# A change to a kernel

A Trainium2 kernel in raw Bass. Each change is traced through the code before it is run; then its result is given, and at the end why.

## The inputs

From the reference program:

~~~python
D_MODEL = 1024
BATCH = 1
SEQ = 256
DEPTH = 2
N_EVEN = (DEPTH + 1) // 2
N_ODD = DEPTH // 2
EPS = 1e-6
ROPE_THETA = 10000.0
Q_BLOCK = 128
GDN_HEADS = 4
GDN_DK = 128
GDN_DV = 128
GDN_CONV = 4
GDN_CHUNK = 64
GDN_QK = GDN_HEADS * GDN_DK
GDN_V = GDN_HEADS * GDN_DV
GDN_CONV_CH = 2 * GDN_QK + GDN_V
MOBA_HEADS = 4
MOBA_DH = 128
MOBA_BLOCK = 256
MOBA_TOPK = 3
MOBA_W = MOBA_HEADS * MOBA_DH
HY_SIZES = (GDN_CONV_CH, GDN_V, GDN_HEADS, GDN_HEADS, MOBA_W, MOBA_W, MOBA_W)
HY_IN = sum(HY_SIZES)
HY_SPLITS = tuple(int(i) for i in np.cumsum(HY_SIZES)[:-1])
HY_OUT = GDN_V + MOBA_W
MLA_HEADS = 8
MLA_Q_RANK = 512
MLA_KV_RANK = 256
MLA_NOPE = 128
MLA_ROPE = 64
MLA_V = 128
MLA_IN = MLA_Q_RANK + MLA_KV_RANK + MLA_ROPE
PEER_HEADS = 8
PEER_NKEYS = 128
PEER_EXPERTS = PEER_NKEYS * PEER_NKEYS
PEER_DKEY = 256
PEER_TOPK = 16
PEER_TOK_CHUNK = 128
GRID_W = 64
HEAD_DIM = 64
ATT_Q_HEADS = 8
ATT_KV_HEADS = 2
ATT_Q_W = ATT_Q_HEADS * HEAD_DIM
HY_WIDTH = 512
HY_ORDER = 2
def setup_inputs(seed=0):
    out = dict(first_inputs(seed))
    for name, value in second_inputs(seed + 1).items():
        if name != "x":
            out[name + "_2"] = value
    return out
def setup_inputs(seed=0):
    import zlib
    import numpy as np
    out = dict(_drawn_inputs(seed))
    spreads = {}
    factors = {'norm_mix': 4.912,
     'norm_ffn': 3.372,
     'gdn_o_norm': 6.533,
     'mla_q_norm': 8.0,
     'mla_kv_norm': 8.0,
     'ln_mix_2': 3.016,
     'attn_qnorm_2': 8.0,
     'attn_knorm_2': 8.0,
     'hy_b1_2': 5.589,
     'hy_b2_2': 4.136,
     'hy_b3_2': 3.303,
     'hy_freq_2': 8.0,
     'gla_b_lr_2': 2.879,
     'gla_onorm_2': 6.891,
     'ln_x_2': 8.0,
     'ln_mem_2': 8.0,
     'x_qnorm_2': 8.0,
     'x_knorm_2': 8.0,
     'ln_mlp_2': 3.728}
    for name, (base, spread) in spreads.items():
        noise = np.random.default_rng([zlib.crc32(name.encode()), seed]).standard_normal(out[name].shape)
        drawn = base * np.exp(spread * noise) if base else spread * noise
        out[name] = jnp.asarray(drawn.astype(out[name].dtype))
    for name, factor in factors.items():
        out[name] = (out[name] * factor).astype(out[name].dtype)
    return out
~~~

## The kernel

This version passes the check below. Parts that the changes do not touch are left out, as marked.

~~~python
from contextlib import ExitStack
import concourse.bass as bass
from concourse import mybir
import numpy as np
F32 = mybir.dt.float32
F32R = mybir.dt.float32r
I32 = mybir.dt.int32
U32 = mybir.dt.uint32
ALU = mybir.AluOpType
ACT = mybir.ActivationFunctionType
AX = mybir.AxisListType.X
P = 128
T = 256
TM = T // P
D = 1024
DC = D // P
EPS = 1e-6
DEPTH = 2
NEG = -1e30
LOW = -3.0e38
GH, GC = 4, 64
# ... lines 22 to 28 left out
UV_RING, UV_W = 4, 2048
GRP = 4
def constant_tables():
# ... lines 32 to 60 left out
    tok = np.arange(T)
    where = np.stack([tok // 64, tok % 64], 0).astype(np.float32)
    row = i % 64
    ang = (where[row // 32] * f16[row % 16][:, None]).astype(np.float32)
    c["axcos"], c["axsin"] = np.cos(ang), np.sin(ang)
# ... lines 66 to 89 left out
CONST_COLS = dict(ident=P, ones=P, blk=P, upto=P, since=P, later=P, before=P, mlow=GC, mup=GC, upto_half=GC, ident_half=GC, rot128=P,
# ... lines 91 to 105 left out
def two_blocks(nc, a, upto=99):
    ctx = ExitStack()
    with ctx:
        S = Signals(nc, ctx)
        def sb(name, n, dt=F32):
            return ctx.enter_context(nc.sbuf_tensor(name, [P, n], dt))
        def two_views(name, n):
            with nc.sbuf_tensor(name, [P, n], F32) as plain:
                pass
            return plain, sb(name + "_split", n, F32R)
        ps = ctx.enter_context(nc.psum_tensor("ps", [P, 8, 512], F32))
        with nc.sbuf_tensor("big", [P, NKEY * T], F32) as big:
            pass
        ring_r = sb("ring_split", RING * RING_W, F32R)
# ... lines 120 to 135 stand in the diff
        def named(tensor, cols):
            out, o = {}, 0
            for k, n in cols.items():
                out[k] = tensor[:, o:o + n]
# ... lines 140 to 148 left out
        class Scratch:
            def __init__(self, expert_ring):
                self.at, self.more, self.end = 0, 0, UV_RING * UV_W if expert_ring else 0
            def get(self, n, dt=None):
# ... lines 153 to 155 left out
                else:
                    assert self.more + n <= self.end, (self.at, self.more, n)
                    v = uvr[:, self.more:self.more + n]
# ... lines 159 to 165 left out
        TE, VE, SE, GE, SP = nc.tensor, nc.vector, nc.scalar, nc.gpsimd, nc.sync
# ... lines 167 to 187 left out
        mm = TE.matmul
        before = {}
# ... lines 190 to 192 left out
        def plan(name, src, kc, n, rows=P, pieces=None):
            weights.append((name, src, kc, n, rows, pieces))
        def weights_in(i):
            return 16 * sum(len(w[5] or [0]) for w in weights[i % RING:i + 1:RING])
        def next_weight(name):
            i = use[0]
            assert weights[i][0] == name, (weights[i][0], name)
# ... lines 200 to 222 left out
            for i in list(weight_done):
                if weight_done[i] is None:
                    weight_done[i] = next(weight_done[j] for j in range(i + 1, use[0]) if weight_done[j])
# ... lines 226 to 232 stand in the diff
            if kc > DC:
                return [(slice(0, kc // 2), slice(0, n)), (slice(kc // 2, kc), slice(0, n))]
            if kc * n <= RING_W // 2:
                return [(slice(0, kc), slice(0, n))]
            return [(slice(0, kc), slice(0, n // 2)), (slice(0, kc), slice(n // 2, n))]
# ... lines 238 to 242 left out
        def high_part(p, like):
            return high_place[p % 2][:, 0:like.free_size()].rearrange("p (c n) -> p c n", c=like.shape[1])
        def next_piece(i, part):
# ... lines 246 to 248 left out
            w_low = piece(p, ring_r)
            return p, high_part(p, w_low), w_low
        def next_slot(name):
            i = use[0]
            assert weights[i][0] == name, (weights[i][0], name)
# ... lines 254 to 257 left out
        def split_steps(name, x_high, x_low, kc, ncols, pool, reader, first=None, arriving=None):
            c, b, left = 0, None, max(1, ncols // P)
            while c < left:
                i = next_slot(name)
                by_chunks = kc > DC
                for half, part in enumerate(slot_pieces(i)):
                    p, w_high, w_low = next_piece(i, part)
                    width = min(P, w_low.shape[2])
                    blocks = range(0, w_low.shape[2], P)
                    if first and c == 0 and list(w_low.shape[1:]) == [DC, 2 * P]:
                        b = acquire(pool)
                        def with_high(group):
                            TE.wait_ge(S["norm_high"], S.nth(TE, "norm_high"))
                            for k in group:
                                for n0 in blocks:
                                    out = ps[:, b, 2 * n0:2 * n0 + T]
                                    mm(out, w_high[:, k, n0:n0 + P], x_high[:, k, :], start=(k == 0 and n0 == 0),
                                       stop=False, skip_group_check=True)
                                    mm(out, w_low[:, k, n0:n0 + P], x_high[:, k, :], start=False, stop=False,
                                       skip_group_check=True)
                        def with_low(k0):
                            TE.wait_ge(S[first], S.nth(TE, first))
                            for k in (k0, k0 + 1):
                                for n0 in blocks:
                                    m = mm(ps[:, b, 2 * n0:2 * n0 + T], w_high[:, k, n0:n0 + P], x_low[:, k, :],
                                           start=False, stop=(k == DC - 1), skip_group_check=True)
# ... lines 284 to 290 left out
                        for k in range(0 if arriving else DC):
                            if k % 2 == 0:
                                TE.wait_ge(S[first], S.nth(TE, first))
                            for n0 in blocks:
                                m = three_passes(ps[:, b, 2 * n0:2 * n0 + T], w_high[:, k, n0:n0 + P],
                                    w_low[:, k, n0:n0 + P], x_high[:, k, :], x_low[:, k, :],
                                    start=(k == 0 and n0 == 0), stop=(k == DC - 1), skip_group_check=True)
# ... lines 298 to 300 left out
                    for n0 in blocks:
                        if c % 2 == 0 and not (by_chunks and half):
                            b = acquire(pool)
                        for kk in range(w_low.shape[1]):
# ... lines 305 to 309 left out
                            wh, wl = w_high[:, kk, n0:n0 + width], w_low[:, kk, n0:n0 + width]
# ... lines 311 to 322 left out
                    else:
                        assert c % 2 == 0 or c == left
# ... lines 325 to 328 left out
        def paired_steps(name, x_pairs, kc, ncols, pool, reader, first):
            for c in range(ncols // P):
                i = next_slot(name)
                b = acquire(pool)
                for half, part in enumerate(slot_pieces(i)):
                    p, w_high, w_low = next_piece(i, part)
                    for kk in range(kc // 2):
# ... lines 336 to 338 left out
                        mm(ps[:, b, :], w_high[:, kk, :], x_pairs[:, k, :, :], start=(k == 0), stop=False,
                           skip_group_check=True)
                        m = mm(ps[:, b, 0:T], w_low[:, kk, :], x_pairs[:, k, 0, :], start=False, stop=(k == kc - 1),
                               skip_group_check=True)
# ... lines 343 to 352 left out
        def split_tm_steps(name, x_high, x_low, ncols, pool, reader):
            c = 0
            while c < ncols:
                i = next_slot(name)
                for half, part in enumerate(slot_pieces(i)):
                    p, w_high, w_low = next_piece(i, part)
                    kc, n = w_low.shape[1], min(T, w_low.shape[2])
                    for n0 in range(0, w_low.shape[2], n):
                        b = acquire(pool)
                        cols = slice(n0, n0 + n)
                        for t in range(TM):
                            tok, out = slice(t * P, (t + 1) * P), ps[:, b, t * n:(t + 1) * n]
                            for k in range(kc):
                                mm(out, x_high[:, k, tok], w_high[:, k, cols], start=(k == 0), stop=False)
                                mm(out, x_high[:, k, tok], w_low[:, k, cols], start=False, stop=False)
                                m = mm(out, x_low[:, k, tok], w_high[:, k, cols], start=False, stop=(k == kc - 1))
# ... lines 369 to 371 left out
                    c += w_low.shape[2]
# ... lines 373 to 383 left out
        def split_high():
            p = split_at["high"]
            split_at["high"] += 1
# ... lines 387 to 391 left out
            SE.activation(high_part(p, w), w, ACT.Copy).then_inc(S["w_high"], 1)
        def split_low():
            p = split_at["low"]
            split_at["low"] += 1
            VE.wait_ge(S["w_high"], p + 1)
            w = piece(p, big)
            VE.tensor_tensor(piece(p, ring_r), w, high_part(p, w).bitcast(F32), ALU.subtract)\
                .then_inc(S["w_split"], 1)
        def split_x_act(src, x_high, ready=None, per=2):
            for c in range(0, src.shape[1], 2):
                if ready:
                    SE.wait_ge(S[ready], S.nth(SE, ready, per))
                SE.activation(x_high[:, c:c + 2, :], src[:, c:c + 2, :], ACT.Copy).then_inc(S["x_high"], 1)
        def split_x_dve(src, x_low, x_high):
            for c in range(0, src.shape[1], 2):
                VE.wait_ge(S["x_high"], S.nth(VE, "x_high"))
                VE.tensor_tensor(x_low[:, c:c + 2, :], src[:, c:c + 2, :], x_high[:, c:c + 2, :].bitcast(F32),
                                 ALU.subtract).then_inc(S["x_split"], 1)
# ... lines 410 to 426 left out
        def evict_act(dst, func=ACT.Copy, frees="act_freed", scale=1.0, n=1):
# ... lines 428 to 435 left out
        def pairs(m, lo=0, hi=None):
            hi = hi or m.shape[1]
            return [m[:, c:min(c + 2, hi), :] for c in range(lo, hi, 2)]
# ... lines 439 to 449 left out
        def norm_squares(src, sq):
            SE.activation(sq, src, ACT.Square).then_inc(S["squares"], 1)
            SE.wait_ge(S["squares"], S.nth(SE, "squares"))
        def norm_act(src, sq, rs, ngroups, mean):
            norm_squares(src, sq)
# ... lines 455 to 466 left out
        eps_col = small[:, 0:1]
# ... lines 468 to 477 left out
        def norm_begun_pe(sq):
            norm_bank.append(acquire("act"))
            for c in range(DC - 2):
                if c % 2 == 0:
                    TE.wait_ge(S["squares"], S.nth(TE, "squares"))
                mm(ps[:, norm_bank[0], 0:T], C["ones"], sq[:, c, :], start=(c == 0), stop=False, skip_group_check=True)
        def norm_ended_pe(sq):
            b = norm_bank.pop()
            TE.wait_ge(S["squares"], S.nth(TE, "squares"))
            for c in (DC - 2, DC - 1):
                m = mm(ps[:, b, 0:T], C["ones"], sq[:, c, :], start=False, stop=(c == DC - 1), skip_group_check=True)
# ... lines 489 to 512 left out
        def shifted_norm_dve(rs, scale, shift, x_low, x_high):
            norm_dve()
            for c in range(DC + 2):
# ... lines 516 to 518 left out
                if c >= 2:
# ... lines 520 to 523 left out
                    VE.scalar_tensor_tensor(out=x_low[:, u, :], in0=h[:, u, :], scalar=shift[:, u:u + 1],
                        in1=x_high[:, u, :].bitcast(F32), op0=ALU.add, op1=ALU.subtract).then_inc(S[signal], 1)
                    if u % 2 == 0:
                        VE.wait_ge(S[signal], S.nth(VE, signal))
        def norm_split_dve(rs, scale, x_low, x_high):
            norm_dve()
            for c in range(0, DC + 2, 2):
# ... lines 531 to 534 left out
                if c >= 2:
                    VE.wait_ge(S["norm_high"], S.nth(VE, "norm_high", 2 if c == 2 else 1))
                    VE.wait_ge(S["h_part"], S.nth(VE, "h_part", 2))
                    u = slice(c - 2, c)
                    VE.tensor_tensor(x_low[:, u, :], h[:, u, :], x_high[:, u, :].bitcast(F32), ALU.subtract)\
# ... lines 540 to 573 left out
        def x_complete(name="x_new"):
            VE.tensor_copy(small[:, 1:2], small[:, 0:1]).then_inc(S[name], 1)
# ... lines 576 to 624 left out
        def exps_act(i, p, st, scale, raw=None):
            SE.wait_ge(S["row_max"], S.nth(SE, "row_max"))
            for t in range(TM):
                signal = "exps" if t else "act_step"
                src = p[i % 2][:, t, :] if raw is None else raw[:, t, :]
                SE.activation(p[i % 2][:, t, :], src, ACT.Exp, scale=scale,
# ... lines 631 to 727 left out
        def plan_cols(name, w, lo, hi):
# ... lines 729 to 866 left out
        def mod_sp():
            mod = a["mod_w"][0].rearrange("(c p) n -> p c n", p=P)
            SP.wait_ge(S["roots_ready"], 2)
            for p in range(HMOD):
                if p >= LATE:
                    SP.wait_ge(S["mod_sum"], p - LATE + 1)
# ... lines 873 to 896 left out
        def mod_cols_act(seg):
            c = 16 + DC * seg
            SE.activation(modv[:, c:c + DC], take("act")[:, 0:DC], ACT.Copy).then_inc(S["mod_part"], 1)
            SE.wait_ge(S["mod_part"], S.nth(SE, "mod_part"))
        def mod_dve(L, lo, hi):
            VE.wait_ge(S["mod_part"], EARLY + (hi - lo) // 2)
# ... lines 903 to 931 left out
        def reduced_dve(dst, ang, shift, turns, name):
            VE.tensor_scalar(turns, ang, 1 / TWO_PI, shift / TWO_PI, ALU.mult, ALU.add).then_inc(S["dve_step"], 1)
            VE.wait_ge(S["dve_step"], S.nth(VE, "dve_step"))
            VE.tensor_scalar(turns, turns, MAGIC, MAGIC, ALU.add, ALU.subtract).then_inc(S["dve_step"], 1)
# ... lines 936 to 1046 left out
        def hybrid_pe():
# ... lines 1048 to 1089 left out
            for lhs, rhs, name in ((z.k, z.k, "kk_out"), (z.k, z.q, "kk_out")):
                b = acquire("dve")
                for n, m_, g in blocks:
                    for w, rows in enumerate(halves):
                        tok = slice(m_ * P + GC * w, m_ * P + GC * w + GC)
# ... lines 1095 to 1207 left out
        def hybrid_act():
# ... lines 1209 to 1222 left out
            def qkv_in(i):
                t = take("act").rearrange("p (c n) -> p c n", n=T)
                SE.activation(z.pad[:, 2 * i:2 * i + 2, 4:260], t, ACT.Copy).then_inc(S["act_step"], 1)
# ... lines 1226 to 1283 left out
            for r in range(ROUNDS):
                k = 1 if r == ROUNDS - 1 else 2
                got = [take("act") for _ in range(k)]
                for t, dst in zip(got, (z.N, z.NT)):
                    SE.activation(dst, t.rearrange("p (g n) -> p g n", g=8), ACT.Copy).then_inc(S["powers"], 1)
# ... lines 1289 to 1324 left out
        def hybrid_dve():
# ... lines 1326 to 1392 left out
            VE.tensor_tensor(split8(z.decT), t, lastdim(gcv[:, :, 0:4], GC), ALU.subtract).then_inc(S["gate_sums"], 1)
# ... lines 1394 to 1417 left out
            VE.tensor_copy(small[:, 1:2], small[:, 0:1]).then_inc(S["n_ready"], 1)
# ... lines 1419 to 1440 left out
            for r in range(ROUNDS):
                VE.tensor_tensor(z.inv, z.inv, tile8(), ALU.add).then_inc(S["inverse_part"], 1)
                VE.wait_ge(S["inverse_part"], S.nth(VE, "inverse_part"))
                VE.tensor_scalar(small[:, 2:3], small[:, 0:1], 1.0, None, ALU.mult).then_inc(S["inverse"], 1)
# ... lines 1445 to 1455 left out
            VE.tensor_scalar(small[:, 2:3], small[:, 0:1], 1.0, None, ALU.mult).then_inc(S["state_ready"], 1)
            VE.wait_ge(S["state_ready"], S.nth(VE, "state_ready"))
            def new_values(c):
                m_, r0 = c // 2, GC * (c % 2)
                rows = slice(r0, r0 + GC)
                t = take("dve").rearrange("p (h d) -> p h d", h=GH)
                VE.tensor_tensor(z.vnew[rows], z.u[rows, 4 * m_:4 * m_ + 4, :], t[rows],
                    ALU.subtract).then_inc(S["v_new"], 1)
                VE.wait_ge(S["v_new"], S.nth(VE, "v_new"))
            def next_state(c):
# ... lines 1466 to 1468 left out
                VE.tensor_scalar(small[:, 2:3], small[:, 0:1], 1.0, None, ALU.mult).then_inc(S["state_ready"], 1)
# ... lines 1470 to 1512 left out
        def latent_angles_dve(step):
# ... lines 1514 to 1521 left out
            if step == 0:
# ... lines 1523 to 1527 left out
                scalars(n, n, MAGIC, MAGIC, ALU.add, ALU.subtract)
# ... lines 1529 to 1531 left out
            elif step == 2:
                scalars(n, r, 1 / TWO_PI, 0.25, ALU.mult, ALU.add)
                scalars(n, n, MAGIC, MAGIC, ALU.add, ALU.subtract)
# ... lines 1535 to 1545 left out
        def tables_back_sp():
            SP.wait_ge(S["q_rotated"], 1)
            for name in ("axsin", "zpos"):
                lo = list(CONST_COLS).index(name)
                cols = slice(sum(list(CONST_COLS.values())[:lo]), sum(list(CONST_COLS.values())[:lo + 1]))
                SP.dma_start(consts[:, cols], a["consts"][:, cols]).then_inc(S["tables_back"], 16)
        def mla_places():
# ... lines 1553 to 1565 left out
            assert r.at <= SCR_N
            low = lambda lo, n: rest_r[:, lo * T:(lo + n) * T].rearrange("p (c n) -> p c n", n=T)
# ... lines 1568 to 1570 left out
        def mla_pe():
# ... lines 1572 to 1619 left out
            def values(i):
                TE.wait_ge(S["probs_turned"], turned[i])
                causal_values_pe(z.v, slice(i * P, (i + 1) * P), z.pt[i % 2])
# ... lines 1623 to 1686 left out
        def mla_dve():
# ... lines 1688 to 1720 left out
            def pair_low(g):
                pair = slice(2 * g, 2 * g + 2)
# ... lines 1723 to 1742 left out
        def peer_places():
# ... lines 1744 to 1759 left out
            assert tail[0] <= NKEY * T
            at = AFTER_EXPERTS
            z.chosen = []
            for _ in range(TM):
                z.chosen.append([g16(uvr[:, at + 128 * k:at + 128 * (k + 1)]) for k in range(3)])
                at += 384
# ... lines 1766 to 1776 stand in the diff
        NG = T // GRP
        EXPED, TURNED, GATED = 48, 52, 56
        h_kept = slice(256, 256 + DC * T)
        h_high = consts_r[:, h_kept]
        h_low_all = ht_r[:]
        parts_of = lambda v: v.rearrange("p (c n) -> p c n", n=T)
        hot_pair = [hot[:, k * 1024:(k + 1) * 1024].rearrange("p (w t n) -> p w t n", w=2, n=P) for k in range(HOTS)]
        prod_high = [hot_r[:, k * T:(k + 1) * T] for k in range(PRODUCTS)]
# ... lines 1785 to 1791 stand in the diff
        MOD_LAG = 4
# ... lines 1793 to 1804 stand in the diff
            return S[f"expert_in_{s}"], 16 * (per_layer * L + e // EXPERTS + 1)
        def three_passes(out, w_high, w_low, x_high, x_low, start, stop, **kw):
            mm(out, w_high, x_high, start=start, stop=False, **kw)
            mm(out, w_high, x_low, start=False, stop=False, **kw)
            return mm(out, w_low, x_high, start=False, stop=stop, **kw)
# ... lines 1810 to 1815 left out
        def peer_pe(L):
# ... lines 1817 to 1832 left out
                if b in freed_by:
                    TE.wait_ge(S[freed_by[b][0]], freed_by[b][1])
            base = u_base[L] = acquired["act"]
            def products(j):
# ... lines 1837 to 1843 stand in the diff
                                     h_low_all[:, t], start=(c == 0), stop=(c == DC - 1))
                m.then_inc(S["tile_for_act"], 1)
            def gates(n):
                TE.wait_ge(S["hot_ready"], NG * L + n + 1)
# ... lines 1848 to 1873 left out
            def outputs(m_):
                e = NKEY + m_
                TE.wait_ge(S["v_split"], NKEY * L + m_ + 1)
                TE.wait_ge(S["product_split"], NKEY * L + m_ + 1)
                p_high, p_low = prod_high[m_ % PRODUCTS], prod_low[m_ % PRODUCTS]
                for t in range(TM):
# ... lines 1880 to 1888 stand in the diff
                if L == DEPTH - 1 and m_ in NET_PE:
                    net_pe(0, NET_PE.index(m_))
                if L == 0 and m_ >= MOD_LAG and (m_ - MOD_LAG) % SEG == SEG - 1 and m_ - MOD_LAG < 7 * SEG:
                    seg = (m_ - MOD_LAG) // SEG
# ... lines 1893 to 1912 left out
        def peer_act(L):
# ... lines 1914 to 1918 left out
                evict_act([dst], frees="peer_q_in")
                if i + 2 < HP // 2:
                    split_high()
            def weight_high(e):
# ... lines 1923 to 1929 stand in the diff
            weight_high(2)
            base = taken["act"]
            def activations(j):
                SE.wait_ge(S["tile_for_act"], base + j + 1)
# ... lines 1934 to 1938 left out
            def scale_hot(n):
                SE.wait_ge(S["hot_raw"], NG * L + n + 1)
                for t in range(GRP):
                    v = hot_pair[n % HOTS][:, 1, t, :]
                    m = SE.activation(v, v, ACT.Copy, scale=by_token[:, 2, n * GRP + t:n * GRP + t + 1])
                m.then_inc(S["hot_ready"], 1)
            def product_high(m_):
                if m_ >= PRODUCTS:
                    SE.wait_ge(S["experts_used"], NKEY * L + m_ - PRODUCTS + 1)
                SE.activation(prod_high[m_ % PRODUCTS], chunks[:, m_, :], ACT.Copy).then_inc(S["product_high"], 1)
            ones = C["ones"].unsqueeze(1).to_broadcast([P, TM, P])
            for j in range(NKEY):
                activations(j)
                weight_high(j + HIGHS)
# ... lines 1953 to 1956 left out
                if j < PEER_TAIL - GATED:
                    SE.activation(chunks[:, GATED + j, :].rearrange("p (m n) -> p m n", m=TM), ones, ACT.Copy)\
# ... lines 1959 to 1968 left out
            for m_ in range(HIGHS, NKEY):
# ... lines 1970 to 1975 left out
                if L == DEPTH - 1 and m_ in NET_ACT:
# ... lines 1977 to 1980 left out
            for n in range(2):
                SE.activation(sums[:, n, :], ps[:, 4 + n, :], ACT.Copy).then_inc(S["sums_left"], 1)
        def top16(vals, val16, idx16, n):
            for r in range(2):
                o = slice(8 * r, 8 * r + 8)
# ... lines 1986 to 1995 left out
        def peer_dve(L):
# ... lines 1997 to 2001 left out
            VE.tensor_copy(small[:, 1:2], small[:, 0:1]).then_inc(S["expert_ring_free"], 1)
# ... lines 2003 to 2010 left out
            for t in range(TM):
# ... lines 2012 to 2039 left out
                VE.tensor_tensor(gate, z.top, z.top[:, :, 0:1].to_broadcast([P, PEER_H, 16]),
                    ALU.subtract).then_inc(S[signal], 1)
# ... lines 2042 to 2086 left out
            for b in range(4):
                signal = "sums_cleared" if b == 3 else "dve_step"
                VE.memset(ps[:, 4 + b, :], 0.0).then_inc(S[signal], 1)
                VE.wait_ge(S[signal], S.nth(VE, signal))
# ... lines 2091 to 2097 stand in the diff
                                 ALU.subtract).then_inc(S["product_split"], 1)
            for j in range(GATED + NG, NKEY):
                apply_gelu(j)
                if j >= NKEY - HIGHS:
                    v_low(j - NKEY + HIGHS)
            for m_ in range(HIGHS, NKEY):
# ... lines 2104 to 2106 left out
                if L == DEPTH - 1 and m_ in NET_DVE:
# ... lines 2108 to 2138 left out
            VE.tensor_copy(small[:, 1:2], small[:, 0:1]).then_inc(S["x_new"], 1)
            VE.wait_ge(S["x_new"], S.nth(VE, "x_new"))
        def peer_sp(L):
            uv = a["peer_uv"][L].rearrange("j p n -> p j n")
            mod = [a["mod_w"][k].rearrange("(c p) n -> p c n", p=P) for k in range(2)]
            SP.wait_ge(S["expert_ring_free"], S.nth(SP, "expert_ring_free"))
            def mod_in(p):
                if p >= 2:
                    SP.wait_ge(S["mod_sum"], HMOD + p - 1)
                k, seg = (1, p // DC) if p < 6 * DC else (0, 5)
                SP.dma_start(mod_piece[p % 2], mod[k][:, p % DC, seg * D:(seg + 1) * D])\
                    .then_inc(S[f"mod_in_{p % 2}"], 16)
            for e in range(NE):
                j = e - EXPERTS
                if 0 <= j < NKEY:
                    SP.wait_ge(S["tile_for_act"], u_base[L] + j + 1)
# ... lines 2155 to 2161 stand in the diff
                    SP.dma_start(consts[:, h_kept], a["consts"][:, h_kept]).then_inc(S["consts_back"], 16)
                    if L == 0:
                        mod_in(0)
                        mod_in(1)
                m_ = e - NKEY - EXPERTS - MOD_LAG
                if L == DEPTH - 1 and m_ + MOD_LAG == NET_LOAD:
                    SP.wait_ge(S["product_split"], NKEY * L + 3 * RING_W // T)
                    load_weight(net_slot[0])
                if L == 0 and m_ >= 0 and m_ % 2 == 0 and m_ // 2 + 2 < NMOD:
                    mod_in(m_ // 2 + 2)
            SP.wait_ge(S["product_split"], NKEY * L + 3 * RING_W // T)
# ... lines 2173 to 2179 stand in the diff
        def close_act():
            for c in range(0, DC, 2):
                SE.wait_ge(S["sums_read"], S.nth(SE, "sums_read"))
                SE.activation(zm.sq[:, c:c + 2, :], x[:, c:c + 2, :], ACT.Square).then_inc(S["squares"], 1)
# ... lines 2184 to 2186 left out
        def close_dve():
            block_norm_dve(zm.rs, V["final_norm"], out=x, name="dve_step")
            VE.tensor_copy(small[:, 1:2], small[:, 0:1]).then_inc(S["x_new"], 1)
            VE.wait_ge(S["x_new"], S.nth(VE, "x_new"))
        def load_weight(i):
            kc, n = weights[i][2:4]
            if i - RING >= 0 and i - RING in weight_done:
                SP.wait_ge(S[weight_done[i - RING][0]], weight_done[i - RING][1])
            if weights[i][5] is None:
                dst = ring_slot(i)[:, 0:kc * n].rearrange("p (c n) -> p c n", c=kc)
                SP.dma_start(dst, weights[i][1]).then_inc(S[f"weights_in_{i % RING}"], 16)
            else:
                for r0, nr, c0, nc_, part in weights[i][5]:
# ... lines 2200 to 2202 left out
                    SP.dma_start(dst, part).then_inc(S[f"weights_in_{i % RING}"], 16)
        def tables_sp():
            SP.wait_ge(S["experts_used"], NKEY * DEPTH)
            SP.dma_start(hyc, a["hyena_tables"]).then_inc(S["tables_in"], 16)
        def ones_sp():
            SP.dma_start(consts[:, 0:2 * P], a["consts"][:, 0:2 * P]).then_inc(S["ones_in"], 16)
        def x_sp():
            SP.dma_start(x, a["xT"].rearrange("(c p) n -> p c n", p=P)).then_inc(S["x_in"], 16)
        def inputs_sp():
            for dst, src in ((consts[:, 2 * P:], a["consts"][:, 2 * P:]),
# ... lines 2213 to 2215 left out
                SP.dma_start(dst, src).then_inc(S["inputs_in"], 16)
        def windows_sp():
            SP.wait_ge(S["mix_split"], 4)
            SP.dma_start(hyc[:, 2048:4096], a["hyena_tables"][:, 2048:4096]).then_inc(S["tables_in"], 16)
        hyc = uvr[:, 0:4096]
# ... lines 2221 to 2224 left out
        def second_places():
# ... lines 2226 to 2229 left out
            after_norm = (r.at, r.more)
            z.ya, z.yb, z.yc = r.mat(4), r.mat(4), r.mat(4)
            after_y = (r.at, r.more)
            z.F = r.get(4096).rearrange("p (o w k n) -> p o w k n", o=2, w=2, k=2)
# ... lines 2234 to 2240 stand in the diff
            z.fb, z.mags = [halves(row(0)), halves(row(1))], [halves(row(2)), halves(r.get(1024))]
            at = lambda lo, n: big[:, SCR + lo:SCR + lo + n]
            parts = lambda v: v.rearrange("p (c n) -> p c n", n=T)
            tokens = lambda v: v.rearrange("p (m n) -> p m n", m=TM)
# ... lines 2245 to 2253 left out
            z.u0, z.u12 = parts(at(u_at, 1024)), parts(uvr[:, 6144:8192])
            z.u = [z.u0[:, c, :] for c in range(4)] + [z.u12[:, c, :] for c in range(8)]
            z.go = parts(at(u_at + 1024, 1024))
            assert u_at + 2048 <= SCR_N
# ... lines 2258 to 2279 left out
            split_at_ = lambda lo, n: rest_r[:, lo:lo + n].rearrange("p (c n) -> p c n", n=T)
# ... lines 2281 to 2283 left out
            z.mn, z.mn_low = parts(uvr[:, 6144:8192]), parts(uvr_r[:, 6144:8192])
            z.mn_high, z.mem_rs = split_at_(SCR_N - 2048, 2048), z.rs6[:, 5:6, :]
            assert base + 7168 <= SCR_N - 2048
# ... lines 2287 to 2294 left out
            z.h_high = parts(uvr_r[:, 4096:4096 + DC * T])
            z.relu = [parts(uvr[:, 6144 + i * 512:6144 + (i + 1) * 512]) for i in range(2)]
            z.act = [parts(uvr[:, 7168 + i * 512:7168 + (i + 1) * 512]) for i in range(2)]
# ... lines 2298 to 2303 left out
        def open_dve():
            VE.tensor_copy(small[:, 1:2], small[:, 0:1]).then_inc(S["places_free"], 1)
# ... lines 2306 to 2310 left out
        def net_pe(L, k):
# ... lines 2312 to 2321 left out
            lhs, rhs = ((w[0:33, FT:FT + 64], C["zpos"][0:33, :]),
                        (w[0:64, FT + 64:FT + 128], z.h1[0:64, :]))[k]
# ... lines 2324 to 2326 left out
        def net_act(L, k):
# ... lines 2328 to 2330 left out
            SE.activation((z.h1, z.h2)[k][0:64, :], z.ang[0:64, :], ACT.Sin).then_inc(S["net_ready"], 1)
            SE.wait_ge(S["net_ready"], S.nth(SE, "net_ready"))
        def net_dve(L, k):
            z = z2
            if k == 0:
                VE.memset(z.h2[64:65, :], 1.0).then_inc(S["dve_step"], 1)
# ... lines 2337 to 2341 left out
            VE.tensor_scalar(z.net[0:64, :], ps[0:64, b, 0:T], V[("hy_b1", "hy_b2")[k]][0:64, L:L + 1],
                V["hy_freq"][0:64, 2 * L + k:2 * L + k + 1], ALU.add, ALU.mult).then_inc(S["net_out"], 1)
            VE.wait_ge(S["net_out"], S.nth(VE, "net_out"))
            reduced_dve(z.ang[0:64, :], z.net[0:64, :], 0.0, z.turns[0:64, :], "net_angles")
        def filter_pe(L):
# ... lines 2347 to 2349 left out
            for o in range(2):
                if o == 1:
                    block_norm_pe(z.sq)
                for t, n in ((0, 2 * o), (0, 2 * o + 1), (1, 2 * o), (1, 2 * o + 1)):
                    b = acquire("dve")
                    mm(ps[:, b, :], z.h2[0:65, t * P:(t + 1) * P], w[0:65, n * 512:(n + 1) * 512], start=True,
# ... lines 2356 to 2360 left out
            for o in range(2):
                TE.wait_ge(S["filter_ready"], S.nth(TE, "filter_ready", 4))
                for part, src in ((0, z.P), (1, z.Q)):
                    for k in range(2):
                        b = acquire("act")
                        for t in range(TM):
                            m = mm(ps[:, b, :], h_fwd[:, t, part * T + k * P:part * T + (k + 1) * P], src[:, t, o, :],
# ... lines 2368 to 2402 left out
        def filter_dve(L):
# ... lines 2404 to 2410 left out
            for o in range(2):
                for t in range(TM):
# ... lines 2413 to 2418 left out
                    VE.tensor_tensor(z.Q[:, t, o, :], b, f, ALU.subtract).then_inc(S["filter_ready"], 1)
# ... lines 2420 to 2457 left out
        def mixers_pe(L):
# ... lines 2459 to 2479 left out
            def values(g, pt):
                b = acquire("dve")
                cols = slice(64 * (g // 2), 64 * (g // 2) + 64)
# ... lines 2483 to 2492 left out
            net = decay_slot[L]
            w_net = ring_slot(net)[:, DECAY:DECAY + 256]
            def logits():
                TE.wait_ge(S["lr_in"], expected["lr_in"])
                TE.wait_ge(S[f"weights_in_{net % RING}"], weights_in(net))
# ... lines 2498 to 2504 left out
                last_use(net, ("logits", expected["logits"]))
            for o in range(2):
# ... lines 2507 to 2528 left out
                for part in range(2):
                    TE.wait_ge(S["y_spectrum"], S.nth(TE, "y_spectrum"))
                    for b, c0 in zip(pair, (0, 2)):
                        for c in (c0, c0 + 1):
                            for k in range(2):
                                m = mm(ps[:, b, (c - c0) * T:(c - c0 + 1) * T], z.Y[:, part, k, c * P:(c + 1) * P],
                                       h_inv[:, 2 * part + k, :], start=(part == 0 and c == c0 and k == 0),
                                       stop=(part == 1 and k == 1), skip_group_check=True)
# ... lines 2537 to 2578 left out
            for d in range(2):
                for odd in ((1, 0) if d == 0 else (0, 1)):
                    b = acquire("dve")
                    rows = slice(64 * odd, 64 * odd + 64)
# ... lines 2583 to 2615 left out
        def mixers_act(L):
# ... lines 2617 to 2635 left out
            def between(i):
# ... lines 2637 to 2644 left out
                else:
                    SE.wait_ge(S["lr_ones"], S.nth(SE, "lr_ones"))
                    t = take("act")
                    SE.activation(z.lr[0:16, :], t[0:16, 0:T], ACT.Copy).then_inc(S["act_step"], 1)
                    SE.wait_ge(S["act_step"], S.nth(SE, "act_step"))
                    SE.activation(z.lr[32:48, :], t[32:48, 0:T], ACT.Copy).then_inc(S["lr_in"], 1)
# ... lines 2651 to 2710 left out
            for j in range(4):
                SE.wait_ge(S["mixed"], S.nth(SE, "mixed"))
                pair = slice(2 * j, 2 * j + 2)
                SE.activation(z.mix_high[:, pair, :], z.mix[:, pair, :], ACT.Copy).then_inc(S["mix_high"], 1)
                SE.wait_ge(S["mix_high"], S.nth(SE, "mix_high"))
        def mixers_dve(L):
# ... lines 2717 to 2743 left out
            def conv_tap(j, lo, hi):
                for c in range(lo, hi):
                    src = z.pad[:, c, j:j + T]
                    if j == 0:
                        VE.tensor_scalar(z.u[c], src, w[:, c, 0:1], None, ALU.mult).then_inc(S["dve_step"], 1)
# ... lines 2749 to 2751 left out
                VE.wait_ge(S["dve_step"], S.nth(VE, "dve_step", hi - lo))
            def between(i):
# ... lines 2754 to 2758 left out
                if i == 5:
                    VE.tensor_copy(small[:, 1:2], small[:, 0:1]).then_inc(S["conv_in"], 1)
# ... lines 2761 to 2775 left out
            for o in range(2):
# ... lines 2777 to 2787 left out
                VE.tensor_tensor(z.Y[:, 1], z.t1, z.Y[:, 1], ALU.subtract).then_inc(S["y_spectrum"], 1)
# ... lines 2789 to 2804 left out
                if o == 0:
# ... lines 2806 to 2808 left out
                    VE.tensor_tensor(z.lg, z.lg, z.e, ALU.subtract).then_inc(S["dve_step"], 1)
# ... lines 2810 to 2855 left out
            VE.tensor_scalar(small[:, 2:3], small[:, 0:1], 1.0, None, ALU.mult).then_inc(S["gla_states"], 1)
# ... lines 2857 to 2865 left out
            VE.tensor_copy(small[:, 1:2], small[:, 0:1]).then_inc(S["mem_ready"], 1)
# ... lines 2867 to 2899 left out
        def split_x_mix(z):
            for j in range(4):
                VE.wait_ge(S["mix_high"], S.nth(VE, "mix_high"))
                pair = slice(2 * j, 2 * j + 2)
                VE.tensor_tensor(z.mix_low[:, pair, :], z.mix[:, pair, :], z.mix_high[:, pair, :].bitcast(F32),
                                 ALU.subtract).then_inc(S["mix_split"], 1)
# ... lines 2906 to 3123 left out
        def mlp_act(L):
            z = z2
            block_norm_act(z.sq, z.rs, "residual_in", split_high)
            for group in PAIRS_AFTER_TWO:
                SE.wait_ge(S["h_part"], S.nth(SE, "h_part", len(group)))
                part = slice(group[0], group[-1] + 1)
                SE.activation(z.h_high[:, part, :], h[:, part, :], ACT.Copy).then_inc(S["norm_high"], 1)
            split_high()
            for p in range(2, 2 * NF + 2):
# ... lines 3133 to 3136 left out
                if p - 2 < NF:
# ... lines 3138 to 3145 left out
                    SE.activation(z.act_high[:, 2 * i:2 * i + 2, :], z.act[i % 2], ACT.Copy).then_inc(S["act_high"],
# ... lines 3147 to 3192 left out
        for L in range(DEPTH):
# ... lines 3194 to 3233 left out
        def _(dve):
            VE.memset(small[:, 0:2], EPS).then_inc(S["dve_step"], 1)
            VE.wait_ge(S["dve_step"], S.nth(VE, "dve_step"))
            VE.memset(small[:, 2:8], 0.0).then_inc(S["inputs_ready"], 1)
# ... lines 3238 to 3252 left out
            VE.tensor_copy(small[:, 1:2], small[:, 0:1]).then_inc(S["x_final"], 1)
# ... lines 3254 to 3317 left out
~~~

## The check

Each version is built for the chip and then run in the instruction-level simulator with its race detector on. The run must end, and the outputs must be finite and agree with the reference within bounds. A version can fail by a data race, a semaphore race, a deadlock, NaN or inf, wrong values, a read of memory that it has not written, or a refusal by the build. The simulator fills memory that was never written with NaN and refuses most reads of bytes that still belong to an earlier tile. The race detector takes semaphore waits and drains, with what follows from them, as order. Queue order serves between TensorE's matmuls and transposes, except in the row-tile case below; on another engine it does not order a compute instruction's write after an earlier compute instruction's read, whatever the distance. It also counts as data races, when nothing orders them, two engines on one PSUM bank and 32-partition quadrant, reads included; two matmuls from different row tiles of one tiling mode into one bank and quadrant; and two Pool instructions in which different Q7 cores both read or both write the same 16 partitions, the cores being counted from each operand's start partition. A wait on an engine's compute instruction covers its earlier compute instructions. Most reads of SBUF or PSUM bytes last written under another tensor's name are refused, padding included.

## Change 1, to the kernel above

~~~diff
--- before.py
+++ after.py
@@ -120,16 +120,19 @@
         rest_r = sb("rest_split", NKEY * T - RING * RING_W, F32R)
         NORM_W = DC * T + 6 * T
         SPLIT_W = D_FF // P * T
-        uvr, uvr_r = two_views("uvr", UV_RING * UV_W)
+        uvr, uvr_r = two_views("uvr", UV_RING * UV_W + 64)
         xt, xt_r = two_views("xt", DC * T)
+        sb("phase_of_low", 16)
         ht, ht_r = two_views("ht", DC * T)
-        high, high_r = two_views("high", 2 * D)
-        sel = high[:, 0:3 * T]
+        sb("phase_of_high", 24)
+        high, high_r = two_views("high", 2 * D + 24)
+        sb("phase_of_hot", 24)
         hot, hot_r = two_views("hot", 2 * 2 * GRP * P)
+        sb("phase_of_consts", 8)
         consts, consts_r = two_views("consts_sb", sum(CONST_COLS.values()))
         vecs = sb("vecs_sb", sum(VEC_COLS.values()))
         modv = sb("modv", 2 * 48)
-        small = sb("small", 256)
+        small = sb("small", 64)
         pos_in = sb("pos_in", T, I32)[:]
         x = xt[:].rearrange("p (c t) -> p c t", t=T)
         h = ht[:].rearrange("p (c t) -> p c t", t=T)
@@ -226,7 +229,7 @@
         pieces = []
         piece_done = {}
         steps_used = [0]
-        high_place = [hot_r[:], high_r[:]]
+        high_place = [hot_r[:], high_r[:, 0:2 * D]]
         split_at = {"high": 0, "low": 0}
         def slot_pieces(i):
             kc, n = weights[i][2:4]
@@ -1766,11 +1769,11 @@
             z.gates = [z.chosen[t][2] for t in range(TM)]
             z.sum = uvr[:, at:at + 8]
             z.by_token = uvr[:, at + 8:at + 8 + 3 * T].rearrange("p (w t) -> p w t", w=3)
-            assert at + 8 + 3 * T <= UV_RING * UV_W
+            assert at + 8 + 3 * T <= UV_RING * UV_W + 64
             return z
         PEER_TAIL = 88
         EXPERTS, HIGHS, PRODUCTS, HOTS, TILES = 5, 3, 4, 2, 3
-        AFTER_EXPERTS = 6 * D
+        AFTER_EXPERTS = 6 * D + 64
         zp = peer_places()
         chunks = big[:].rearrange("p (j t) -> p j t", t=T)
         by_token = zp.by_token
@@ -1785,7 +1788,13 @@
         prod_low = [hot_r[:, 1024 + k * T:1024 + (k + 1) * T] for k in range(PRODUCTS)]
         sums = hot[:].rearrange("p (b n) -> p b n", n=512)
         sum_banks = (4, 6, 5, 7)
-        experts_high = [high_r[:, 0:D], high_r[:, D:2 * D], uvr_r[:, EXPERTS * D:(EXPERTS + 1) * D]]
+        LOW_PHASE = ((0, 4, 8, 20, 28), (2, 4, 12, 16, 18))
+        HIGH_PHASE = ((0, 4, 28), (12, 24, 36))
+        def high_places(L):
+            h0, h1, h2 = HIGH_PHASE[L]
+            return [high_r[:, h0:h0 + D], high_r[:, D + h1:2 * D + h1],
+                    uvr_r[:, EXPERTS * D + h2:(EXPERTS + 1) * D + h2]]
+        experts_high = [high_places(L) for L in range(DEPTH)]
         iota_ps = ps[:, 7, 0:P]
         NMOD = 7 * DC
         SEG = 16
@@ -1793,12 +1802,16 @@
         AHEAD = 4
         mod_piece = [uvr[:, AFTER_EXPERTS + s * D:AFTER_EXPERTS + (s + 1) * D] for s in range(2)]
         mod_sum = [ht[:, s * D:(s + 1) * D] for s in range(2)]
-        def expert(e):
-            return uvr[:, e % EXPERTS * D:(e % EXPERTS + 1) * D]
-        def expert_low(e):
-            return uvr_r[:, e % EXPERTS * D:(e % EXPERTS + 1) * D]
-        def expert_high(e):
-            return experts_high[e % HIGHS]
+        def expert_at(L, e):
+            s = e % EXPERTS
+            lo = s * D + LOW_PHASE[L][s]
+            return slice(lo, lo + D)
+        def expert(L, e):
+            return uvr[:, expert_at(L, e)]
+        def expert_low(L, e):
+            return uvr_r[:, expert_at(L, e)]
+        def expert_high(L, e):
+            return experts_high[L][e % HIGHS]
         def expert_in(L, e):
             s = e % EXPERTS
             per_layer = len(range(s, 2 * NKEY, EXPERTS))
@@ -1837,7 +1850,7 @@
                 TE.wait_ge(S["u_split"], NKEY * L + j + 1)
                 if j >= 4:
                     TE.wait_ge(S["gelu_taken"], NKEY * L + j - 3)
-                w_low, w_high = expert_low(j), expert_high(j)
+                w_low, w_high = expert_low(L, j), expert_high(L, j)
                 for c in range(DC):
                     e, t = slice(c * P, (c + 1) * P), slice(c * T, (c + 1) * T)
                     m = three_passes(ps[:, (base + j) % 4, 0:T], w_high[:, e], w_low[:, e], h_high[:, t],
@@ -1880,9 +1893,9 @@
                     tok = slice(t * P, (t + 1) * P)
                     for n in range(2):
                         f, out = slice(n * 512, (n + 1) * 512), ps[:, 4 + 2 * t + n, :]
-                        mm(out, p_high[:, tok], expert_high(e)[:, f], start=False, stop=False, skip_group_check=True)
-                        mm(out, p_high[:, tok], expert_low(e)[:, f], start=False, stop=False, skip_group_check=True)
-                        m = mm(out, p_low[:, tok], expert_high(e)[:, f], start=False, stop=False, skip_group_check=True)
+                        mm(out, p_high[:, tok], expert_high(L, e)[:, f], start=False, stop=False, skip_group_check=True)
+                        mm(out, p_high[:, tok], expert_low(L, e)[:, f], start=False, stop=False, skip_group_check=True)
+                        m = mm(out, p_low[:, tok], expert_high(L, e)[:, f], start=False, stop=False, skip_group_check=True)
                 m.then_inc(S["experts_used"], 1)
             for m_ in range(NKEY):
                 outputs(m_)
@@ -1923,7 +1936,7 @@
                 SE.wait_ge(*expert_in(L, e))
                 if e >= NKEY + HIGHS:
                     SE.wait_ge(S["experts_used"], NKEY * L + e - HIGHS - NKEY + 1)
-                SE.activation(expert_high(e), expert(e), ACT.Copy).then_inc(S["expert_high"], 1)
+                SE.activation(expert_high(L, e), expert(L, e), ACT.Copy).then_inc(S["expert_high"], 1)
             weight_high(0)
             weight_high(1)
             evict_act([z.sc[:, t, g:g + 4, :] for t in range(TM) for g in range(0, HP, 4)], frees="key_scores", n=8)
@@ -2091,7 +2104,7 @@
             def v_low(m_):
                 e = NKEY + m_
                 VE.wait_ge(S["expert_high"], NE * L + e + 1)
-                VE.tensor_tensor(expert_low(e), expert(e), expert_high(e).bitcast(F32), ALU.subtract)\
+                VE.tensor_tensor(expert_low(L, e), expert(L, e), expert_high(L, e).bitcast(F32), ALU.subtract)\
                     .then_inc(S["v_split"], 1)
                 VE.wait_ge(S["product_high"], NKEY * L + m_ + 1)
                 VE.tensor_tensor(prod_low[m_ % PRODUCTS], chunks[:, m_, :], prod_high[m_ % PRODUCTS].bitcast(F32),
@@ -2155,7 +2168,7 @@
                 elif j >= NKEY:
                     SP.wait_ge(S["experts_used"], NKEY * L + j - NKEY + 1)
                 src = uv[:, e, 0:D] if e < NKEY else uv[:, e - NKEY, D:2 * D]
-                SP.dma_start(expert(e), src).then_inc(expert_in(L, e)[0], 16)
+                SP.dma_start(expert(L, e), src).then_inc(expert_in(L, e)[0], 16)
                 if e == NKEY + EXPERTS - 1:
                     SP.wait_ge(S["gates_out"], NG * (L + 1))
                     SP.wait_ge(S["gelu_taken"], NKEY * (L + 1))
@@ -2173,7 +2186,7 @@
         def peer_pool(L):
             for j in range(NKEY):
                 GE.wait_ge(S["expert_high"], NE * L + j + 1)
-                GE.tensor_tensor(expert_low(j), expert(j), expert_high(j).bitcast(F32), ALU.subtract)\
+                GE.tensor_tensor(expert_low(L, j), expert(L, j), expert_high(L, j).bitcast(F32), ALU.subtract)\
                     .then_inc(S["u_split"], 1)
         def close_pe():
             block_norm_pe(zm.sq)
@@ -2234,7 +2247,7 @@
             z.sinv = r.get(8)
             after_f = (r.at, r.more)
             back = lambda to: rewind(r, to)
-            z.h1, z.h2, z.ang, z.turns, z.net = (uvr[:, 6144 + T * k:6144 + T * (k + 1)] for k in range(5))
+            z.h1, z.h2, z.ang, z.turns, z.net = (uvr[:, 6208 + T * k:6208 + T * (k + 1)] for k in range(5))
             z.P, z.Q, z.A = (r.get(2048).rearrange("p (m o n) -> p m o n", m=TM, o=2) for _ in range(3))
             halves = lambda v: [v[:, 0:512], v[:, 512:1024]]
             row = lambda m: big[:, SCR + after_norm[0] + 1024 * m:SCR + after_norm[0] + 1024 * m + 1024]
~~~

### Trace

1. Hunks in order.
- Hunk 1: `uvr` grows from 8192 to 8256 columns and `high` from 2048 to 2072. Four unused spacers of 16, 24, 24 and 8 columns appear, `small` falls from 256 to 64, and `sel` goes.
- Hunk 2: `high_place[1]` becomes `high_r[:, 0:2 * D]`.
- Hunk 3: the peer bound gains 64 and `AFTER_EXPERTS` becomes 6208.
- Hunk 4: per-layer `LOW_PHASE`, `HIGH_PHASE` and `high_places(L)`.
- Hunk 5: `expert`, `expert_low` and `expert_high` take L.
- Hunks 6 to 11: callers on PE, ACT, DVE, SP and Pool pass L.
- Hunk 12: `z.h1` to `z.net` move from 6144 to 6208.
- No semaphore, wait or PSUM bank changes.

2. Space. Additions are 64 + 16 + 24 + 24 + 24 + 8 = 160 columns, and `small` returns 192. Net is 32 fp32 columns less, or 128 bytes a partition, unless allocation rounding adds a few tens of bytes. The change does not grow the total in any notable way.

3. Do the plain and split views still share bytes? `two_views` opens the plain tensor, closes it, and then allocates the split one of the same `n`. Each spacer stands before a whole `two_views` call, never between its two allocations, so both views start at one address. The spacers are never read.

4. Low slots in layer 0, phases (0, 4, 8, 20, 28):
- slot 0 is 0..1024
- slot 1 is 1028..2052
- slot 2 is 2056..3080
- slot 3 is 3092..4116
- slot 4 is 4124..5148

Each start is past the previous end. The third high place is 5120 + 28 = 5148..6172, which begins exactly where slot 4 ends. No overlap.

5. Low slots in layer 1, phases (2, 4, 12, 16, 18): 2..1026, 1028..2052, 2060..3084, 3088..4112, 4114..5138. The third high place is 5156..6180. Disjoint again, and 6180 is below `AFTER_EXPERTS` = 6208.

6. High places in `high`. Layer 0 has 0..1024 and 1028..2052. Layer 1 has 12..1036 and 1048..2072. The tensor is 2 * 1024 + 24 = 2072 wide, so the last one ends on the last column. All slices are D wide, so the operand shapes in `peer_pe` are unchanged.

7. Tail of `uvr`. `chosen` takes 2 * 384 columns from 6208 to 6976, `z.sum` 6976..6984, and `by_token` 6984..7752, under the asserted 8256. `mod_piece[1]` is 7232..8256, ending exactly at the tensor's end. `at` and the mod pieces both follow `AFTER_EXPERTS`, so the two keep their relative places. Overwriting the choices is still held by `SP.wait_ge(S["gates_out"], NG * (L + 1))` before `mod_in(0)`.

8. Loops. At e = 0 in layer 0, SP fills 0..1024, ACT copies it to `high` 0..1024, and Pool rewrites the same 0..1024 after `GE.wait_ge(S["expert_high"], NE * L + j + 1)`. PE waits for `u_split`. At e = 5 the slot is 0 again and SP waits `tile_for_act` for j = 0, the completed last matmul of that tile. For e = 130, slot 0 and high place 1: DVE's `v_low(2)` uses `expert_low(L, e)` with e = 130, and PE's `outputs(2)` uses `NKEY + m_` = 130. All five engines index with the same absolute e and L. At e = 255, slot 0 and place 0, the same holds.

9. Is any caller left with the wrong L? `peer_pe`, `peer_act`, `peer_dve`, `peer_sp` and `peer_pool` all have L as parameter, and their inner functions close over it. `expert_at` is defined at the same level as its users. Indices are e % 5 with five phases and e % 3 with three places. No shape or index error shows. Hidden lines could hold another call, but none is printed.

10. Does a layer change create a race, since layer 1's slot 0 is 2..1026 and layer 0's was 0..1024? Layer 1 loads start only after `SP.wait_ge(S["expert_ring_free"], ...)`, signalled once per layer by DVE. That one wait precedes all five first loads, so it is not per slot, and reaching a few columns into a neighbour's old range needs nothing finer. Before layer 0 the region is also scratch, under the same signal.

11. High place 0 in layer 1 reaches 1036, into the old second half. `high_place[1]` is one weight piece over 0..2048, and place 0 already overlapped it. The printed `evict_act([dst], frees="peer_q_in")` calls come before `weight_high(0)`, so ACT has taken the query products first. The wait covers pieces, not halves. Columns 2048..2072 belong to no weight piece.

12. Can `high_part` misread the wider tensor? It slices `high_place[p % 2][:, 0:like.free_size()]`, and hunk 2 holds the view to 2048. Other whole-tensor uses of `high` are not printed.

13. Net buffers: h1 6208..6464, h2 6464..6720, ang 6720..6976, turns 6976..7232, net 7232..7488. In layer 1 of the peer they are written while experts still run, as `net_pe(0, ...)` sits in the loop over `outputs`. The live third high place ends at 6180, so the shift is needed and sufficient: at 6144 h1 would have met columns 6144..6180. The gates are done by then, so `by_token` is no longer live, and mod pieces are loaded only for L == 0.

14. The net now straddles other 256-wide parts: h2 lies over `z.u12` chunks 1 and 2, and over both halves of `z.relu`. `filter_pe` reads h2 into banks acquired for DVE, whose takes wait for those matmuls, and DVE's convolution comes later. The union still falls in 6144..8192, inside the same buffers as before. Waits for a second net pass are in lines left out and cannot be judged. `hyc` 0:4096 waits for all `experts_used`, and `h_high` ends at 6144; neither touches the new range.

15. Operand legality. All phases are whole fp32 columns, so starts are multiples of 4 bytes; the Trainium skill on SBUF asks only for a multiple of the element size. Partitions are unchanged, so Pool cores and quadrants are too. The PE reads the F32R view as before, written by ACT or by DVE and Pool.

16. `small` at 64: printed uses are columns 0..8, and the memsets cover 0:2 and 2:8. `sel` has no printed reader. A hidden wider use of `small`, or a use of `sel`, would stop the build; no printed line shows one.

17. Weighing. The riskiest new access is h1 beside the third expert-high place in layer 1; 6180 < 6208 closes it. Next is the exact abutment at 5148 in layer 0, which is disjoint. The remaining doubt lies in hidden uses of `sel`, `small` and the second net pass. The forecast is a pass.

Verdict before the run: it passes the check (chance of passing: 86 in 100).

### Result

The version passed the check. It also gave the right result on a Trainium2 chip.

## Why change 1 passed

A near version failed with a data race:

~~~text
RaceCondition: Single-core race (core 0)
WRITE(uvr_split) without proper synchronization with prior op WRITE(uvr) that updates expert_in_4 to 16, but this WRITE only waited on expert_in_4 >= 0. The prior op is SDMA packets on HWDGE queue of SP (qSPDynamicHW) engines 0,1,2,3,4,5,6,7,8,9,10,11,12,13,14,15 (#58 on engine 0).
Prior Instruction I-36140 :  SP DMACopy out=[dt.float32@uvr_set+4124:[[8256, 128], [1, 1024]]] in=[dt.float32@peer_uv_set+1048576:[[2048, 128], [1, 1024]]] queue=qSPDynamicHW mode=Copy oob_is_err=True cce_op=AluOpType.bypass single_packet=False ant_dge_precooked=True  update:S[expert_in_4]+=16
[cut]
~~~

From that version to this one:

~~~diff
--- before.py
+++ after.py
@@ -1790,5 +1790,5 @@
         sum_banks = (4, 6, 5, 7)
         LOW_PHASE = ((0, 4, 8, 20, 28), (2, 4, 12, 16, 18))
-        HIGH_PHASE = ((0, 4, 24), (12, 24, 36))
+        HIGH_PHASE = ((0, 4, 28), (12, 24, 36))
         def high_places(L):
             h0, h1, h2 = HIGH_PHASE[L]
@@ -2248,5 +2248,5 @@
             after_f = (r.at, r.more)
             back = lambda to: rewind(r, to)
-            z.h1, z.h2, z.ang, z.turns, z.net = (uvr[:, 6144 + T * k:6144 + T * (k + 1)] for k in range(5))
+            z.h1, z.h2, z.ang, z.turns, z.net = (uvr[:, 6208 + T * k:6208 + T * (k + 1)] for k in range(5))
             z.P, z.Q, z.A = (r.get(2048).rearrange("p (m o n) -> p m o n", m=TM, o=2) for _ in range(3))
             halves = lambda v: [v[:, 0:512], v[:, 512:1024]]
~~~

In layer 0, low slot 4 has phase 28 and covers columns 4 * 1024 + 28 = 4124 to 5148 of `uvr`. The third high place, in the same tensor, begins at `EXPERTS * D + h2` = 5120 + 28 = 5148, with no column to spare. `HIGH_PHASE = ((0, 4, 28), (12, 24, 36))` keeps the two apart.

The near version has 24 there, so that place is 5144..6168 and shares columns 5144..5148 with slot 4. The message's prior write is I-36140, the DMA at `uvr_set+4124`, 1024 wide. Its source offset 1048576 is 4 * 128 * 2048, so it is expert 4's load in layer 0. The later write is to `uvr_split`, likely ACT's `weight_high(2)`: the message does not name that instruction. `SE.wait_ge(*expert_in(L, e))` waits only for the expert it copies, which fits `expert_in_4 >= 0`. Nothing orders the copy of expert 2 after the load of expert 4.

The rule comes from the message: a write by one of SP's DMAs and an engine's write to shared bytes need a wait between them. With 28 no bytes are shared, so no wait is needed. Layer 1 has a gap: slot 4 ends at 5138 and the place begins at 5156. In the kernel before the change slot 4 ended at 5120, where the third place began.

The trace in hindsight. The forecast was right. Step 4 decided it: "which begins exactly where slot 4 ends", 5148 against 5148, recounted and true. Step 17 ranked this abutment second, behind the net buffers beside 6180, although the near run broke at the abutment.

Steps 9, 12, 14 and 16 leave points to hidden lines: other callers, whole uses of `high`, the second net pass, and wider uses of `small` or any use of `sel`. The pass settles these for the build and the simulator, and the chip run gave the right result too. The net buffers at 6144 with the third place ending at 6180, which step 13 weighs, have no message of their own: not run alone.

To carry over. When ring slots in one tensor get separate offsets per slot and layer, recompute each slot's start and end against its neighbour, including the last slot against the buffer that follows it. A wait on one slot's load does not cover a few columns shared with another slot that is loaded later.
